# A change to a kernel

A Trainium2 kernel in Tile for eight cores. Each change is traced through the code before it is run; then its result is given, and at the end why.

## The inputs

From the reference program:

~~~python
D_MODEL = 1024
BATCH = 1
SEQ = 1024
DEPTH = 2
N_MIXERS = 2
EXPAND = 2
D_INNER = EXPAND * D_MODEL
A_CHUNK = 128
A_GROUPS = 8
A_GROUP_DIM = D_INNER // A_GROUPS
B_HEADDIM = 64
B_HEADS = D_INNER // B_HEADDIM
B_GROUPS = 8
B_HEADS_PER_GROUP = B_HEADS // B_GROUPS
B_STATE = 128
B_CONV = 4
B_CHUNK = 128
B_GN = B_GROUPS * B_STATE
B_CONV_DIM = D_INNER + 2 * B_GN
B_IN_DIM = D_INNER + B_CONV_DIM + B_HEADS
N_A_LAYERS = (DEPTH + 1) // N_MIXERS
N_B_LAYERS = DEPTH // N_MIXERS
NORM_EPS = 1e-6
LN_EPS = 1e-5
kernel_name = "hybrid_sgu_ssd_interleaved"
_drawn_inputs = setup_float32
def setup_float32(seed: int = 0) -> dict:
    key = jax.random.key(0)
    ks = jax.random.split(key, 20)
    f32 = jnp.float32
    nA, nB = N_A_LAYERS, N_B_LAYERS
    x = jax.random.normal(ks[0], (BATCH, SEQ, D_MODEL), f32)
    norm_w = 1.0 + 0.02 * jax.random.normal(ks[1], (DEPTH, D_MODEL), f32)
    final_norm_w = 1.0 + 0.02 * jax.random.normal(ks[2], (D_MODEL,), f32)
    a_w_in = jax.random.normal(ks[3], (nA, D_MODEL, 3 * D_INNER), f32) * D_MODEL ** -0.5
    a_ln_w = 1.0 + 0.02 * jax.random.normal(ks[4], (nA, D_INNER), f32)
    a_ln_b = 0.02 * jax.random.normal(ks[5], (nA, D_INNER), f32)
    a_w_s = jax.random.normal(ks[6], (nA, A_GROUPS, A_CHUNK, A_CHUNK), f32) * A_CHUNK ** -0.5
    a_b_s = 1.0 + 0.1 * jax.random.normal(ks[7], (nA, A_GROUPS, A_CHUNK), f32)
    a_w_out = jax.random.normal(ks[8], (nA, D_INNER, D_MODEL), f32) * D_INNER ** -0.5
    b_w_in = jax.random.normal(ks[9], (nB, D_MODEL, B_IN_DIM), f32) * D_MODEL ** -0.5
    b_conv_w = jax.random.normal(ks[10], (nB, B_CONV, B_CONV_DIM), f32) * B_CONV ** -0.5
    b_conv_b = 0.02 * jax.random.normal(ks[11], (nB, B_CONV_DIM), f32)
    dt0 = jnp.exp(jax.random.uniform(ks[12], (nB, B_HEADS), f32, np.log(1e-3), np.log(1e-1)))
    b_dt_bias = dt0 + jnp.log(-jnp.expm1(-dt0))
    b_a_log = jnp.log(jax.random.uniform(ks[13], (nB, B_HEADS), f32, 1.0, 16.0))
    b_d_skip = 1.0 + 0.1 * jax.random.normal(ks[14], (nB, B_HEADS), f32)
    b_norm_w = 1.0 + 0.02 * jax.random.normal(ks[15], (nB, D_INNER), f32)
    b_w_out = jax.random.normal(ks[16], (nB, D_INNER, D_MODEL), f32) * D_INNER ** -0.5
    return {"x": x, "norm_w": norm_w, "final_norm_w": final_norm_w,
            "a_w_in": a_w_in, "a_ln_w": a_ln_w, "a_ln_b": a_ln_b, "a_w_s": a_w_s, "a_b_s": a_b_s,
            "a_w_out": a_w_out,
            "b_w_in": b_w_in, "b_conv_w": b_conv_w, "b_conv_b": b_conv_b, "b_dt_bias": b_dt_bias,
            "b_a_log": b_a_log, "b_d_skip": b_d_skip, "b_norm_w": b_norm_w, "b_w_out": b_w_out}
def setup_float32(seed=0):
    import zlib
    import numpy as np
    out = dict(_drawn_inputs(seed))
    spreads = {}
    factors = {'final_norm_w': 2.783,
     'a_ln_w': 7.191,
     'a_ln_b': 6.761,
     'b_conv_b': 3.19,
     'b_norm_w': 4.342}
    for name, (base, spread) in spreads.items():
        noise = np.random.default_rng([zlib.crc32(name.encode()), seed]).standard_normal(out[name].shape)
        drawn = base * np.exp(spread * noise) if base else spread * noise
        out[name] = __import__('jax').numpy.asarray(drawn.astype(out[name].dtype))
    for name, factor in factors.items():
        out[name] = (out[name] * factor).astype(out[name].dtype)
    return out
def setup_inputs():
    return {k: jnp.asarray(v).astype(jnp.bfloat16) for k, v in setup_float32(0).items()}
~~~

## The kernel

This version passes the check below.

~~~python
import concourse.bass as bass
from concourse import mybir
ALL = ("core_a", "core_b", "hbm")
BF = mybir.dt.bfloat16
F32 = mybir.dt.float32
AF = mybir.ActivationFunctionType
OP = mybir.AluOpType
ET = mybir.EngineType
AX = mybir.AxisListType
PIECES = [(0, 256), (256, 256), (512, 256), (768, 256)]
def input_shard_spec():
    return {
        "x": (None, ALL, None),
        "a_w_out": (None, None, ALL),
        "b_w_out": (None, None, ALL),
    }
def kernel(tc, ins, outs):
    nc = tc.nc
    out = outs[0]
    V, S, G, T = nc.vector, nc.scalar, nc.gpsimd, nc.tensor
    import contextlib
    with contextlib.ExitStack() as st:
        pool = st.enter_context(tc.sbuf_pool(name="sb", bufs=1))
        wk = st.enter_context(tc.sbuf_pool(name="wk", bufs=3))
        ps = st.enter_context(tc.psum_pool(name="ps", bufs=1))
        def sb(name, shape, dt=BF):
            return pool.tile(shape, dt, name=name)
        def pmm(w=512):
            t = ps.tile([128, 512], F32, name="mm", tag="mm", bufs=4)
            return t
        xt = sb("xt", [128, 1024])
        nc.sync.dma_start(out=xt[:, 0:512], in_=ins["x"][0][:, 0:512])
        nc.scalar.dma_start(out=xt[:, 512:1024], in_=ins["x"][0][:, 512:1024])
        nwr = sb("nwr", [8, 128])
        nc.scalar.dma_start(out=nwr[:], in_=ins["norm_w"][0].rearrange("(k p) -> k p", p=128))
        S.preload_act_table_set("natural_log_exp_and_others")
        pid = nc.sync.partition_id()
        Q = nc.sync
        wv = sb("wv", [128, 8, 256])
        wzu = sb("wzu", [128, 8, 512])
        wao = sb("wao", [128, 16, 128])
        wz = sb("wz", [128, 8, 260])
        wxb = sb("wxb", [128, 8, 512])
        fwb = sb("fwb", [128, 128])
        wbo = sb("wbo", [128, 16, 128])
        awin = ins["a_w_in"][0].rearrange("(k p) n -> p k n", p=128)
        bwin = ins["b_w_in"][0].rearrange("(k p) n -> p k n", p=128)
        Q.dma_start(out=wv[:], in_=awin[:, :, bass.ds(pid * 256 + 4096, 256)])
        stg = sb("stg", [32, 128])
        rows = {}
        nr = [0]
        def prow(name, ap, n, pat=None):
            rows[name] = nr[0]
            d = stg[nr[0]:nr[0] + n, :]
            Q.dma_start(out=d, in_=ap)
            nr[0] += n
        def two(ap):
            return ap.rearrange("(i p) -> i p", p=128)
        wsr = sb("wsr", [128, 128])
        Q.dma_start(out=wsr[:], in_=ins["a_w_s"][0, bass.ds(pid, 1)].rearrange("o t s -> (o t) s"))
        lnbb = sb("lnbb", [128, 256])
        Q.dma_start(out=lnbb[:], in_=ins["a_ln_b"][:, bass.ds(pid * 256, 256)].to_broadcast([128, 256]))
        bsr = sb("bsr", [1, 128])
        Q.dma_start(out=bsr[:], in_=ins["a_b_s"][0, bass.ds(pid, 1), :])
        prow("lnw", two(ins["a_ln_w"][0, bass.ds(pid * 256, 256)]), 2)
        prow("nw1", two(ins["norm_w"][1, bass.ds(pid * 128, 128)]), 1)
        for tap in range(4):
            prow(f"cwx{tap}", two(ins["b_conv_w"][0, tap, bass.ds(pid * 256, 256)]), 2)
        prow("cwB", ins["b_conv_w"][0, :, bass.ds(pid * 128 + 2048, 128)], 4)
        prow("cwC", ins["b_conv_w"][0, :, bass.ds(pid * 128 + 3072, 128)], 4)
        prow("cbx", two(ins["b_conv_b"][0, bass.ds(pid * 256, 256)]), 2)
        prow("cbB", two(ins["b_conv_b"][0, bass.ds(pid * 128 + 2048, 128)]), 1)
        prow("cbC", two(ins["b_conv_b"][0, bass.ds(pid * 128 + 3072, 128)]), 1)
        bnwb = sb("bnwb", [128, 256])
        NR = nr[0]
        Q.dma_start(out=wzu[:, :, 0:256], in_=awin[:, :, bass.ds(pid * 256, 256)])
        Q.dma_start(out=wzu[:, :, 256:512], in_=awin[:, :, bass.ds(pid * 256 + 2048, 256)])
        hv = sb("hv", [128, 3, 4])
        def loadsA():
            V.memset(wao[0:1, 0, 0:1], 0.0)
            V.memset(wz[0:1, 0, 0:1], 0.0)
            Q.dma_start(out=wao[:], in_=ins["a_w_out"][0].rearrange("(k p) n -> p k n", p=128))
            Q.dma_start(out=wz[:, :, 0:256], in_=bwin[:, :, bass.ds(pid * 256, 256)])
            Q.dma_start(out=wz[:, :, 256:260], in_=bwin[:, :, bass.ds(pid * 4 + 6144, 4)])
            for i, nme in enumerate(("b_dt_bias", "b_a_log", "b_d_skip")):
                Q.dma_start(out=hv[:, i, :], in_=ins[nme][:, bass.ds(pid * 4, 4)].to_broadcast([128, 4]))
        def loadsB(part):
            if part == 0:
                V.memset(wxb[0:1, 0, 256:512], 0.0)
                Q.dma_start(out=wxb[:, :, 256:384], in_=bwin[:, :, bass.ds(pid * 128 + 4096, 128)])
                Q.dma_start(out=wxb[:, :, 384:512], in_=bwin[:, :, bass.ds(pid * 128 + 5120, 128)])
            else:
                V.memset(wxb[0:1, 0, 0:256], 0.0)
                Q.dma_start(out=wxb[:, :, 0:256], in_=bwin[:, :, bass.ds(pid * 256 + 2048, 256)])
        def loadsC():
            V.memset(fwb[0:1, 0:1], 0.0)
            V.memset(wbo[0:1, 0, 0:1], 0.0)
            V.memset(bnwb[0:1, 0:1], 0.0)
            Q.dma_start(out=bnwb[:], in_=ins["b_norm_w"][:, bass.ds(pid * 256, 256)].to_broadcast([128, 256]))
            Q.dma_start(out=fwb[:], in_=ins["final_norm_w"][bass.ds(pid * 128, 128)].unsqueeze(0).to_broadcast([128, 128]))
            Q.dma_start(out=wbo[:], in_=ins["b_w_out"][0].rearrange("(k p) n -> p k n", p=128))
        ident = sb("ident", [128, 128])
        ones = sb("ones", [128, 128])
        um = sb("um", [128, 128])
        t1m = sb("t1m", [128, 128])
        mhalf = sb("mhalf", [128, 16], F32)
        V.memset(ones[:], 1.0)
        V.memset(mhalf[:], -0.5)
        eps6 = sb("eps6", [128, 1], F32)
        V.memset(eps6[:], 1e-6)
        G.affine_select(out=um[:], in_=ones[:], compare_op=OP.is_ge, fill=0.0, base=0, pattern=[[1, 128]], channel_multiplier=-1)
        G.affine_select(out=ident[:], in_=um[:], compare_op=OP.is_ge, fill=0.0, base=0, pattern=[[-1, 128]], channel_multiplier=1)
        G.affine_select(out=t1m[:], in_=ones[:], compare_op=OP.is_gt, fill=0.0, base=0, pattern=[[-1, 128]], channel_multiplier=1)
        def warm(n):
            wrm = pmm()
            for _ in range(n):
                T.matmul(wrm[:].rearrange("p (a b) -> p a b", a=4), ones[:], ones[:].unsqueeze(1).to_broadcast([128, 4, 128]), start=True, stop=True)
        warm(9)
        NP = len(PIECES)
        xnT = [sb(f"xnT{h}", [128, 8, 4, 128]) for h in range(2)]
        x2 = sb("x2", [128, 8, 128])
        stg_all = sb("stg_all", [128, 8, 8, 6], F32)
        gA = [sb(f"gA{p}", [128, 8, 2, n]) for p, (t0, n) in enumerate(PIECES)]
        hst = [sb(f"hst{p}", [128, 8, n // 128], F32) for p, (t0, n) in enumerate(PIECES)]
        late = [sb(f"late{p}", [128, 8 * (n // 128) * 130]) for p, (t0, n) in enumerate(PIECES)]
        hnP = [late[p][:, 0:8 * n].rearrange("p (r t) -> p r t", r=8) for p, (t0, n) in enumerate(PIECES)]
        gB = gA
        fin = [late[p][:].rearrange("p (r c d) -> p r c d", r=8, d=130) for p, (t0, n) in enumerate(PIECES)]
        shared = [x2, stg_all, *xnT, *gA, *hst, *late]
        with tc.collective(replica_groups=[list(range(8))], shared_outs=[t[:] for t in shared], sems=len(shared) + 4 * NP) as cc:
            semit = iter(cc.sems)
            def send(dst, src, pat, repeat=True):
                s = next(semit)
                kw = {"repeat": pat} if repeat else {"rearrange": pat}
                inc = cc.remote_dma_broadcast_einops(dst, src, remote_sem=s, **kw)
                cc.wait_inc(s, inc, acquire=[dst])
            def rsqrt(dst, src, n, scale, eps):
                t = wk.tile([128, 16], F32, name="rsq", tag="rsq", bufs=4)
                G.tensor_scalar(out=t[:, 0:n], in0=src, scalar1=scale, scalar2=eps, op0=OP.mult, op1=OP.add)
                G.tensor_tensor(out=dst, in0=t[:, 0:n], in1=mhalf[:, 0:n], op=OP.pow)
            with tc.manual_schedule(engines={ET.PE, ET.DVE, ET.Activation, ET.Pool}):
                program(locals())
def program(L):
    class N:
        pass
    o = N()
    o.__dict__.update(L)
    nc, tc, out, V, S, G, T, wk, ps, sb, pmm, send, rsqrt = (o.nc, o.tc, o.out, o.V, o.S, o.G, o.T, o.wk, o.ps, o.sb, o.pmm, o.send, o.rsqrt)
    xt, wv, wzu, wao, wz, wxb, wbo = o.xt, o.wv, o.wzu, o.wao, o.wz, o.wxb, o.wbo
    ident, ones, um, t1m = o.ident, o.ones, o.um, o.t1m
    xnT, x2, stg_all, gA, hst, hnP, gB, fin, rows = o.xnT, o.x2, o.stg_all, o.gA, o.hst, o.hnP, o.gB, o.fin, o.rows
    NP = len(PIECES)
    def bk(kind, shape, dt):
        w = 1024 if dt == BF else 512
        a = ps.tile([128, w], dt, name="bk" + kind, tag="bk" + kind, bufs=1)
        n = 1
        for d in shape[1:]:
            n *= d
        a = a[0:shape[0], 0:n]
        if len(shape) == 3:
            a = a.rearrange("p (a b) -> p a b", b=shape[2])
        return a
    eps6 = o.eps6
    sq = sb("sq", [128, 1024])
    ss = sb("ss", [128, 5], F32)
    S.activation(sq[:, 0:512], xt[:, 0:512], AF.Square, scale=1.0 / 32, accum_out=ss[:, 0:1])
    V.scalar_tensor_tensor(out=sq[:, 512:1024], in0=xt[:, 512:1024], scalar=1.0 / 1024, in1=xt[:, 512:1024], op0=OP.mult, op1=OP.mult, accum_out=ss[:, 1:2])
    S.activation(ss[:, 2:3], ss[:, 0:1], AF.Identity, bias=eps6[:])
    S.activation(ss[:, 3:4], ss[:, 1:2], AF.Ln, bias=ss[:, 2:3])
    S.activation(ss[:, 4:5], ss[:, 3:4], AF.Exp, scale=-0.5)
    xn = sb("xn", [128, 1024])
    xnl = [sb(f"xnl{h}", [128, 512]) for h in range(2)]
    for h in range(2):
        V.tensor_scalar(out=xn[:, h * 512:(h + 1) * 512], in0=xt[:, h * 512:(h + 1) * 512], scalar1=ss[:, 4:5], scalar2=None, op0=OP.mult)
    tpn = bk('st', [128, 8], BF)
    T.transpose(tpn, o.nwr[:], ident[0:8, 0:8])
    nw0 = sb("nw0", [128, 8])
    V.tensor_copy(nw0[:], tpn)
    for h in range(2):
        tp = bk(('sm', 'tr')[h], [128, 512], BF)
        for k in range(4):
            T.transpose(tp[:, k * 128:(k + 1) * 128], xn[:, (h * 4 + k) * 128:(h * 4 + k + 1) * 128], ident[:])
        for j in (0, 2):
            xq = xnl[h][:].rearrange("p (k t) -> p k t", k=4)[:, j:j + 2]
            V.tensor_tensor(out=xq, in0=tp.rearrange("p (k t) -> p k t", k=4)[:, j:j + 2], in1=nw0[:, h * 4 + j:h * 4 + j + 2].unsqueeze(2).to_broadcast([128, 2, 128]), op=OP.mult)
            send(xnT[h][:, :, j:j + 2, :], xq, "R p k t -> S p R k t")
    send(x2[:], xt[:].rearrange("p (s d) -> p s d", s=8), "R p S d -> S p R d", repeat=False)
    NR = o.NR
    tpw = bk('y', [128, 128], BF)
    T.transpose(tpw, o.wsr[:], ident[:])
    wsT = sb("wsT", [128, 128])
    V.tensor_tensor(out=wsT[:], in0=tpw, in1=um[:], op=OP.mult)
    Ct = sb("Ct", [128, 2, 128])
    for i in range(2):
        cps = bk(('sm', 'st')[i], [128, 128], F32)
        T.matmul(cps, o.lnbb[:, i * 128:(i + 1) * 128], wsT[:], start=True, stop=False)
        T.matmul(cps, ones[0:1, :], o.bsr[:], start=False, stop=True)
        S.copy(Ct[:, i, :], cps)
    vraw = sb("vraw", [128, 8, 256])
    vhat = sb("vhat", [128, 8, 256])
    st_l = sb("st_l", [128, 8, 6], F32)
    def vmm(p, b, ks):
        for c_ in range(2):
            for k in ks:
                T.matmul(p[:, c_ * 256:(c_ + 1) * 256], xnT[k // 4][:, b * 2 + c_, k % 4, :], wv[:, k, :], start=(k == 0 and c_ == 0), stop=(k == 7), skip_group_check=True)
    def vev(p, b):
        for c_ in range(2):
            V.bn_stats(st_l[:, b * 2 + c_, :], p[:, c_ * 256:(c_ + 1) * 256])
        S.copy(vraw[:, 2 * b:2 * b + 2, :], p[:].rearrange("p (c d) -> p c d", c=2))
    o.warm(2)
    pv_ = [pmm() for _ in range(4)]
    for ks in ((0, 1), (2, 3)):
        for b in range(4):
            vmm(pv_[b], b, ks)
    def pv(name, i=0):
        c = rows[name] + i
        return prm[:, c:c + 1]
    dg = sb("dg", [128, 4, 4, 128])
    def mkdg(ct):
        for tap in range(4):
            col = pv(f"cwx{tap}", ct) if ct < 2 else pv("cwB" if ct == 2 else "cwC", tap)
            V.tensor_scalar(out=dg[:, ct, tap, :], in0=ident[:], scalar1=col, scalar2=None, op0=OP.mult)
    prm = sb("prm", [128, NR], F32)
    for b in range(4):
        vmm(pv_[b], b, range(4, 8))
        vev(pv_[b], b)
        if b == 2:
            tps = bk('tr', [128, NR], BF)
            T.transpose(tps, o.stg[0:NR, :], ident[0:NR, 0:NR])
    send(stg_all[:], st_l[:], "R p c s -> S p R c s")
    S.preload_act_table(AF.Silu)
    o.loadsA()
    V.tensor_copy(prm[:], tps)
    mkdg(0)
    mkdg(1)
    mv = sb("mv", [128, 8, 2], F32)
    rv = sb("rv", [128, 8], F32)
    def lnf(p):
        for c in (2 * p, 2 * p + 1):
            V.bn_aggr(mv[:, c, :], stg_all[:, :, c, :])
        rsqrt(rv[:, 2 * p:2 * p + 2], mv[:, 2 * p:2 * p + 2, 1], 2, 1.0, 1e-5)
        for c in (2 * p, 2 * p + 1):
            V.tensor_scalar(out=vhat[:, c, :], in0=vraw[:, c, :], scalar1=mv[:, c, 0:1], scalar2=rv[:, c:c + 1], op0=OP.subtract, op1=OP.mult)
    zus = {}
    def zu(p):
        t0, n = PIECES[p]
        c0, ncn = t0 // 128, n // 128
        zs = wk.tile([128, 2, n], BF, name="zsA", tag="zsA", bufs=2)
        us = wk.tile([128, 2, n], BF, name="usA", tag="usA", bufs=2)
        zus[p] = us
        qs = []
        for ct in range(4):
            q = pmm()
            qs.append(q)
            for k in range(8):
                T.matmul(q[:, 0:n].rearrange("p (c t) -> p c t", t=128), wzu[:, k, ct * 128:(ct + 1) * 128], xnT[k // 4][:, c0:c0 + ncn, k % 4, :], start=(k == 0), stop=(k == 7))
            if ct < 2:
                S.activation(zs[:, ct, :], q[:, 0:n], AF.Silu)
            else:
                V.tensor_tensor(out=us[:, ct - 2, :], in0=q[:, 0:n], in1=zs[:, ct - 2, :], op=OP.mult)
    def mix(p):
        t0, n = PIECES[p]
        c0, ncn = t0 // 128, n // 128
        us = zus[p]
        gsrc = wk.tile([128, 2, n], BF, name="gsA", tag="gsA", bufs=3)
        for i in range(2):
            q = pmm()
            for c in range(ncn):
                T.matmul(q[:, c * 128:(c + 1) * 128], vhat[:, c0 + c, i * 128:(i + 1) * 128], wsT[:], start=True, stop=True)
            m = wk.tile([128, n], BF, name="mA", tag="mA", bufs=2)
            V.scalar_tensor_tensor(out=m[:].rearrange("p (c t) -> p c t", t=128), in0=q[:, 0:n].rearrange("p (c t) -> p c t", t=128), scalar=pv("lnw", i), in1=Ct[:, i, :].unsqueeze(1).to_broadcast([128, ncn, 128]), op0=OP.mult, op1=OP.add)
            V.tensor_tensor(out=gsrc[:, i, :], in0=m[:], in1=us[:, i, :], op=OP.mult)
        send(gA[p][:], gsrc[:], "R p i t -> S p R i t")
    hb = sb("hb", [128, 1024])
    hsqs, hrs, Rbs = {}, {}, {}
    def aout(p):
        t0, n = PIECES[p]
        c0, ncn = t0 // 128, n // 128
        q = pmm()
        for c in range(ncn):
            T.matmul(q[:, c * 128:(c + 1) * 128], x2[:, c0 + c, :], ident[:], start=(c == 0), stop=False, skip_group_check=True)
        for k in range(16):
            T.matmul(q[:, 0:n], wao[:, k, :], gA[p][:, k // 2, k % 2, :], start=False, stop=(k == 15), skip_group_check=True)
        hw = wk.tile([128, n], BF, name="hw", tag="hw", bufs=2)
        V.tensor_scalar(out=hw[:], in0=q[:, 0:n], scalar1=pv("nw1"), scalar2=None, op0=OP.mult)
        hsq = wk.tile([128, n], BF, name="hsq", tag="hsq", bufs=2)
        S.activation(hsq[:], q[:, 0:n], AF.Square)
        S.copy(hb[:, t0:t0 + n], q[:, 0:n])
        hsqs[p] = hsq
        send(hnP[p], hw[:], "R p t -> S p R t")
    def hsum(p):
        t0, n = PIECES[p]
        ncn = n // 128
        sp = bk('sm', [128, 4], F32)
        for c in range(ncn):
            T.matmul(sp[:, c:c + 1], hsqs[p][:, c * 128:(c + 1) * 128], ones[:, 0:1], start=True, stop=True)
        hl = wk.tile([128, 4], F32, name="hl", tag="hl", bufs=2)
        V.tensor_copy(hl[:, 0:ncn], sp[:, 0:ncn])
        send(hst[p][:], hl[:, 0:ncn], "R p c -> S p R c")
    def hrstd(p):
        t0, n = PIECES[p]
        ncn = n // 128
        hss = wk.tile([128, 4], F32, name="hss", tag="hss", bufs=2)
        V.tensor_reduce(out=hss[:, 0:ncn], in_=hst[p][:].rearrange("p r c -> p c r"), axis=AX.X, op=OP.add)
        hr = wk.tile([128, 4], F32, name="hr", tag="hr", bufs=4)
        rsqrt(hr[:, 0:ncn], hss[:, 0:ncn], ncn, 1.0 / 1024, 1e-6)
        hrs[p] = [hr, None]
    def hdg(p):
        t0, n = PIECES[p]
        hr = hrs[p][0]
        dgr = wk.tile([128, n], BF, name="dgr", tag="dgr", bufs=2)
        for c in range(n // 128):
            V.tensor_scalar(out=dgr[:, c * 128:(c + 1) * 128], in0=ident[:], scalar1=hr[:, c:c + 1], scalar2=None, op0=OP.mult)
        hrs[p][1] = dgr
    def hR(p):
        t0, n = PIECES[p]
        rp = pmm()
        T.matmul(rp[:, 0:n], ones[:], hrs[p][1][:], start=True, stop=True)
        Rb = wk.tile([128, n], F32, name="Rb", tag="Rb", bufs=2)
        S.copy(Rb[:], rp[:, 0:n])
        Rbs[p] = Rb
    def bconst():
        hvf = sb("hvf", [128, 3, 4], F32)
        V.tensor_copy(hvf[:], o.hv[:])
        dsk = sb("dsk", [128, 2], F32)
        for i in range(2):
            G.tensor_copy(dsk[0:64, i:i + 1], hvf[0:64, 2, 2 * i:2 * i + 1])
            G.tensor_copy(dsk[64:128, i:i + 1], hvf[64:128, 2, 2 * i + 1:2 * i + 2])
        dgD = sb("dgD", [128, 2, 128])
        for i in range(2):
            G.tensor_scalar(out=dgD[:, i, :], in0=ident[:], scalar1=dsk[:, i:i + 1], scalar2=None, op0=OP.mult)
        o.hvf, o.dgD = hvf, dgD
    lnf(0)
    zu(0)
    mix(0)
    o.loadsB(0)
    lnf(1)
    zu(1)
    mix(1)
    o.loadsB(1)
    mkdg(2)
    lnf(2)
    bconst()
    zu(2)
    mix(2)
    lnf(3)
    mkdg(3)
    aout(0)
    zu(3)
    hsum(0)
    mix(3)
    aout(1)
    hrstd(0)
    hdg(0)
    aout(2)
    hsum(1)
    hR(0)
    hvf, dgD = o.hvf, o.dgD
    pre = sb("pre", [128, 4, 1028])
    V.memset(pre[:, :, 0:3], 0.0)
    prev = sb("prev", [128, 256], F32)
    prevb = sb("prevb", [128, 256])
    prevb7 = sb("prevb7", [128, 256])
    one1 = sb("one1", [128, 1], F32)
    V.memset(one1[:], 1.0)
    nA = sb("nA", [128, 4], F32)
    st = [dict() for _ in range(NP)]
    chs = [dict() for _ in range(8)]
    def zdt(p, c):
        D = st[p]
        if c == 0:
            D["z"] = wk.tile([128, 2, 256], BF, name="zB", tag="zB", bufs=2)
            D["zr"] = wk.tile([128, 2, 256], BF, name="zr", tag="zr", bufs=2)
            D["dtr"] = wk.tile([128, 2, 4], F32, name="dtr", tag="dtr", bufs=2)
        q = pmm()
        for k in range(8):
            T.matmul(q[:, 0:260], hnP[p][:, k, c * 128:(c + 1) * 128], wz[:, k, :], start=(k == 0), stop=(k == 7))
        rc = hrs[p][0][:, c:c + 1]
        V.scalar_tensor_tensor(out=D["dtr"][:, c, :], in0=q[:, 256:260], scalar=rc, in1=hvf[:, 0, :], op0=OP.mult, op1=OP.add)
        S.activation(D["zr"][:, c, :], q[:, 0:256], AF.Copy, scale=rc)
    def dts(p):
        D = st[p]
        m4 = 8
        def w4(name, k=1, dt=F32):
            return wk.tile([128, m4 * k], dt, name=name, tag=name, bufs=2)
        dflat = D["dtr"][:].rearrange("p c j -> p (c j)")
        if p == 0:
            S.activation(nA[:], hvf[:, 1, :], AF.Exp)
            V.tensor_scalar(out=nA[:], in0=nA[:], scalar1=-1.0, scalar2=None, op0=OP.mult)
        na = w4("na")
        V.scalar_tensor_tensor(out=na[:], in0=dflat, scalar=-1.0, in1=dflat, op0=OP.mult, op1=OP.min)
        e1 = w4("e1")
        S.activation(e1[:], na[:], AF.Exp)
        l1 = w4("l1")
        S.activation(l1[:], e1[:], AF.Ln, bias=1.0)
        D["dtp"] = dtp = w4("dtp", 2)
        V.scalar_tensor_tensor(out=dtp[:, 0:m4], in0=dflat, scalar=0.0, in1=l1[:], op0=OP.max, op1=OP.add)
        dA = w4("dA")
        V.tensor_tensor(out=dA[:].rearrange("p (c j) -> p c j", j=4), in0=dtp[:, 0:m4].rearrange("p (c j) -> p c j", j=4), in1=nA[:].unsqueeze(1).to_broadcast([128, 2, 4]), op=OP.mult)
        D["dAh"] = dAh = w4("dAh", 1, BF)
        D["dAl"] = dAl = w4("dAl", 1, BF)
        V.tensor_copy(dAh[:], dA[:])
        V.tensor_tensor(out=dAl[:], in0=dA[:], in1=dAh[:], op=OP.subtract)
        D["sr"] = []
        for c in range(2):
            sr = wk.tile([128, 4, 128], BF, name="sr", tag="sr", bufs=4)
            G.tensor_tensor(out=sr[:], in0=um[:].unsqueeze(1).to_broadcast([128, 4, 128]), in1=dAh[:, c * 4:c * 4 + 4].unsqueeze(2).to_broadcast([128, 4, 128]), op=OP.mult)
            D["sr"].append(sr)
    def dcs(p):
        D = st[p]
        cs = bk("sm", [128, 3, 8], F32)
        for h, dAx in enumerate((D["dAh"], D["dAl"])):
            for i, Lm in enumerate((um, t1m, ones)):
                T.matmul(cs[:, i, :], Lm[:], dAx[:], start=(h == 0 and i == 0), stop=(h == 1), skip_group_check=True)
        ec = wk.tile([128, 3, 8], F32, name="ec", tag="ec", bufs=2)
        S.activation(ec[:], cs, AF.Exp)
        D["ec"] = ec
    def dtp2(p):
        D = st[p]
        V.tensor_tensor(out=D["dtp"][:, 8:16], in0=D["dtp"][:, 0:8], in1=D["ec"][:, 1, :], op=OP.mult)
    def dseg(p, c):
        D = st[p]
        if c == 0:
            D["dec"] = wk.tile([128, 2, 4, 128], BF, name="dec", tag="dec", bufs=2)
        sg = pmm()
        T.matmul(sg[:], t1m[:], D["sr"][c][:].rearrange("p j l -> p (j l)"), start=True, stop=True)
        S.activation(D["dec"][:, c].rearrange("p j l -> p (j l)"), sg[:], AF.Exp)
    def xmm(p, cts):
        t0, n = PIECES[p]
        for ct in cts:
            q = pmm()
            for k in range(8):
                T.matmul(q[:, 0:n], wxb[:, k, ct * 128:(ct + 1) * 128], hnP[p][:, k, :], start=(k == 0), stop=(k == 7))
            V.tensor_tensor(out=pre[:, ct, 3 + t0:3 + t0 + n], in0=q[:, 0:n], in1=Rbs[p][:], op=OP.mult)
    def conv(p, cts):
        t0, n = PIECES[p]
        D = st[p]
        if "xc" not in D:
            D["xc"] = wk.tile([128, 4, n], BF, name="xc", tag="xc", bufs=2)
        xc = D["xc"]
        for ct in cts:
            q2 = pmm()
            for tap in range(4):
                T.matmul(q2[:, 0:n], dg[:, ct, tap, :], pre[:, ct, t0 + tap:t0 + tap + n], start=(tap == 0), stop=(tap == 3))
            cb = pv("cbx", ct) if ct < 2 else pv("cbB" if ct == 2 else "cbC")
            S.activation(xc[:, ct, :], q2[:, 0:n], AF.Silu, bias=cb)
    def zsilu(p):
        S.activation(st[p]["z"][:], st[p]["zr"][:], AF.Silu)
    def set6():
        S.preload_act_table_set("natural_log_exp_and_others")
    def set18():
        S.preload_act_table(AF.Silu)
    def b4(ap):
        return ap.unsqueeze(2).to_broadcast([128, 4, 64])
    def r4(ap):
        return ap.rearrange("p (j d) -> p j d", j=4)
    def s1a(p):
        D = st[p]
        xc = D["xc"]
        cb = bk("sm", [128, 2, 128], F32)
        tb = bk("y", [128, 2, 128], BF)
        for c in range(2):
            T.matmul(cb[:, c, :], xc[:, 2, c * 128:(c + 1) * 128], xc[:, 3, c * 128:(c + 1) * 128], start=True, stop=True)
        for c in range(2):
            T.transpose(tb[:, c, :], xc[:, 2, c * 128:(c + 1) * 128], ident[:])
        D["tb"] = tb
        cbm = wk.tile([128, 2, 128], BF, name="cbm", tag="cbm", bufs=1)
        V.tensor_tensor(out=cbm[:], in0=cb, in1=um[:].unsqueeze(1).to_broadcast([128, 2, 128]), op=OP.mult)
        D["wT"] = wT = wk.tile([128, 2, 4, 128], BF, name="wT", tag="wT", bufs=2)
        if p < NP - 1:
            V.tensor_tensor(out=wT[:], in0=D["dec"][:], in1=cbm[:].unsqueeze(2).to_broadcast([128, 2, 4, 128]), op=OP.mult)
        else:
            for c, E in ((0, V), (1, G)):
                E.tensor_tensor(out=wT[:, c], in0=D["dec"][:, c], in1=cbm[:, c].unsqueeze(1).to_broadcast([128, 4, 128]), op=OP.mult)
    def s1b(p):
        D = st[p]
        xc = D["xc"]
        tp = bk("st", [128, 2, 256], BF)
        for c in range(2):
            for i in range(2):
                T.transpose(tp[:, c, i * 128:(i + 1) * 128], xc[:, i, c * 128:(c + 1) * 128], ident[:])
        D["xtok"] = xtok = wk.tile([128, 2, 128], BF, name="xtok", tag="xtok", bufs=2)
        S.copy(xtok[:], D["tb"])
        D["xd"] = xd = wk.tile([128, 2, 2, 256], BF, name="xd", tag="xd", bufs=2)
        for c in range(2):
            dp = D["dtp"][:].rearrange("p (a m) -> p a m", a=2)[:, :, c * 4:c * 4 + 4]
            V.tensor_tensor(out=xd[:, c].rearrange("p a (j d) -> p a j d", j=4), in0=r4(tp[:, c, 0:256]).unsqueeze(1).to_broadcast([128, 2, 4, 64]), in1=dp.unsqueeze(3).to_broadcast([128, 2, 4, 64]), op=OP.mult)
        D["g"] = wk.tile([128, 2, 256], BF, name="g", tag="g", bufs=2)
        D["gs"] = wk.tile([128, 4], F32, name="gs", tag="gs", bufs=2)
        D["gn"] = wk.tile([128, 2, 256], BF, name="gn", tag="gn", bufs=2)
    def s0(cg):
        p, c = cg // 2, cg % 2
        if 0 < cg < 7:
            G.tensor_tensor(out=r4(prev[:]), in0=r4(prev[:]), in1=b4(st[p]["ec"][:, 2, c * 4:c * 4 + 4]), op=OP.mult)
    def stmm(p):
        D = st[p]
        D["stp"] = stp = bk("st" if p < NP - 1 else "sm", [128, 2, 256], F32)
        for c in range(2 if p < NP - 1 else 1):
            T.matmul(stp[:, c, :], D["xtok"][:, c, :], D["xd"][:, c, 1, :], start=True, stop=True)
    def ymm(cg):
        p, c = cg // 2, cg % 2
        D = st[p]
        sl = slice(c * 128, (c + 1) * 128)
        xc, xd, wT = D["xc"], D["xd"], D["wT"]
        D["y%d" % c] = y = bk("tr" if c and cg < 7 else "y", [128, 512], F32) if cg < 7 else pmm()
        for j in range(4):
            T.matmul(y[:, j * 64:(j + 1) * 64], wT[:, c, j, :], xd[:, c, 0, j * 64:(j + 1) * 64], start=(j == 0), stop=False, skip_group_check=True)
        for i in range(2):
            T.matmul(y[:, i * 128:(i + 1) * 128], xc[:, i, sl], dgD[:, i, :], start=False, stop=True, skip_group_check=True)
        if cg == 7:
            return
        yoff(cg)
    def yoff(cg):
        p, c = cg // 2, cg % 2
        D = st[p]
        if cg > 0:
            T.matmul(D["y%d" % c][:, 256:512], D["xc"][:, 3, c * 128:(c + 1) * 128], (prevb if cg < 7 else prevb7)[:], start=False, stop=True, skip_group_check=True)
    def prevup(cg):
        p, c = cg // 2, cg % 2
        stp = st[p]["stp"]
        if cg == 6:
            V.tensor_tensor(out=prevb7[:], in0=prev[:], in1=stp[:, c, :], op=OP.add)
            return
        if cg == 0:
            V.tensor_copy(prev[:], stp[:, c, :])
        else:
            V.tensor_tensor(out=prev[:], in0=prev[:], in1=stp[:, c, :], op=OP.add)
        S.copy(prevb[:], prev[:])
    def yev(cg, mid=None):
        p, c = cg // 2, cg % 2
        D = st[p]
        y, ec = D["y%d" % c], D["ec"]
        g = D["g"][:, c, :]
        if cg > 0:
            yo = wk.tile([128, 256], F32, name="yo", tag="yo", bufs=2)
            V.tensor_tensor(out=r4(yo[:]), in0=r4(y[:, 256:512]), in1=b4(ec[:, 0, c * 4:c * 4 + 4]), op=OP.mult)
            if mid is not None:
                mid()
            yb = wk.tile([128, 256], BF, name="yb", tag="yb", bufs=2)
            V.tensor_tensor(out=yb[:], in0=yo[:], in1=y[:, 0:256], op=OP.add)
            V.tensor_tensor(out=g, in0=yb[:], in1=D["z"][:, c, :], op=OP.mult)
        else:
            V.tensor_tensor(out=g, in0=y[:, 0:256], in1=D["z"][:, c, :], op=OP.mult)
    def sqs(cg):
        p, c = cg // 2, cg % 2
        D = st[p]
        gq = wk.tile([128, 256], BF, name="gq", tag="gq", bufs=2)
        g = D["g"][:, c, :]
        if c and cg < 7:
            V.scalar_tensor_tensor(out=gq[:], in0=g, scalar=1.0, in1=g, op0=OP.mult, op1=OP.mult, accum_out=D["gs"][:, c:c + 1])
        else:
            S.activation(gq[:], g, AF.Square, accum_out=D["gs"][:, c:c + 1])
    def lrsqrt(dst, src, n, scale):
        t = wk.tile([128, 16], F32, name="lrs", tag="lrs", bufs=4)
        S.activation(t[:, 0:n], src, AF.Ln, scale=scale, bias=eps6[:])
        S.activation(dst, t[:, 0:n], AF.Exp, scale=-0.5)
    def grs(p, cs):
        D = st[p]
        c0, c1 = cs[0], cs[-1] + 1
        dst, src = D["gs"][:, 2 + c0:2 + c1], D["gs"][:, c0:c1]
        if p < NP - 1:
            rsqrt(dst, src, c1 - c0, 1.0 / 256, 1e-6)
        else:
            lrsqrt(dst, src, c1 - c0, 1.0 / 256)
    def gnorm(cg):
        p, c = cg // 2, cg % 2
        D = st[p]
        V.scalar_tensor_tensor(out=D["gn"][:, c, :], in0=D["g"][:, c, :], scalar=D["gs"][:, 2 + c:3 + c], in1=o.bnwb[:], op0=OP.mult, op1=OP.mult)
    def s4(p, cs):
        D = st[p]
        m = len(cs)
        c0, c1 = cs[0], cs[-1] + 1
        if c0 == 0:
            D["gsrc"] = wk.tile([128, 2, 256], BF, name="gsB", tag="gsB", bufs=2)
        tg = bk("tr", [128, 2, m * 128], BF)
        for c in cs:
            for i in range(2):
                T.transpose(tg[:, i, (c - c0) * 128:(c - c0 + 1) * 128], D["gn"][:, c, i * 128:(i + 1) * 128], ident[:])
        sl = slice(c0 * 128, c1 * 128)
        if p == NP - 1 and c0 == 0:
            V.tensor_copy(D["gsrc"][:, :, sl], tg)
        else:
            S.copy(D["gsrc"][:, :, sl], tg)
        send(gB[p][:, :, :, sl], D["gsrc"][:, :, sl], "R p i t -> S p R i t")
    def bout(p, c, ks=range(16)):
        t0, n = PIECES[p]
        D = st[p]
        if ks[0] == 0:
            if c == 0:
                D["msg"] = wk.tile([128, 2, 130], BF, name="msg", tag="msg", bufs=2)
            D["bq%d" % c] = q = pmm()
            T.matmul(q[:, 0:128], hb[:, t0 + c * 128:t0 + (c + 1) * 128], ident[:], start=True, stop=False)
        q = D["bq%d" % c]
        for k in ks:
            T.matmul(q[:, 0:128], gB[p][:, k // 2, k % 2, c * 128:(c + 1) * 128], wbo[:, k, :], start=False, stop=(k == 15))
    def bev(p, c, part=2):
        msg, q = st[p]["msg"], st[p]["bq%d" % c]
        if part != 1:
            V.tensor_tensor(out=msg[:, c, 0:128], in0=q[:, 0:128], in1=o.fwb[:], op=OP.mult)
        if part == 0:
            return
        fq = wk.tile([128, 128], BF, name="fq", tag="fq", bufs=2)
        S.activation(fq[:], q[:, 0:128], AF.Square, accum_out=msg[:, c, 128:130].bitcast(F32))
    def bsend(p, cs=(0, 1)):
        c0, c1 = cs[0], cs[-1] + 1
        send(fin[p][:, :, c0:c1, :].bitcast(F32), st[p]["msg"][:, c0:c1, :].bitcast(F32), "R p c d -> S p R c d")
    def finA(p, cs=(0, 1), act=True):
        fss = wk.tile([128, 4], F32, name="fss", tag="fss", bufs=4)
        k = len(cs)
        c0, c1 = cs[0], cs[-1] + 1
        V.tensor_reduce(out=fss[:, 0:k].unsqueeze(2), in_=fin[p][:, :, c0:c1, 128:130].bitcast(F32).rearrange("p r c o -> p c (r o)"), axis=AX.X, op=OP.add)
        fr = wk.tile([128, 4], F32, name="fr", tag="fr", bufs=4)
        for i, c in enumerate(cs):
            st[p]["fr%d" % c] = fr[:, i:i + 1]
        if act:
            lrsqrt(fr[:, 0:k], fss[:, 0:k], k, 1.0 / 1024)
        else:
            rsqrt(fr[:, 0:k], fss[:, 0:k], k, 1.0 / 1024, 1e-6)
    def finB(p, cs=(0, 1)):
        t0, n = PIECES[p]
        for i, c in enumerate(cs):
            ot = wk.tile([128, 8, 128], BF, name="ot", tag="ot", bufs=6)
            V.tensor_scalar(out=ot[:], in0=fin[p][:, :, c, 0:128], scalar1=st[p]["fr%d" % c], scalar2=None, op0=OP.mult)
            nc.sync.dma_start(out=out[0, t0 + c * 128:t0 + (c + 1) * 128, :], in_=ot[:].rearrange("p r d -> p (r d)"))
    set6()
    for p in range(NP):
        a = 2 * (p - 1)
        q = p - 1
        if p == 0 or p > 2:
            zdt(p, 0)
        zdt(p, 1)
        dts(p)
        if p == 0:
            aout(3)
        xmm(p, (2, 3))
        if p == 1:
            o.loadsC()
        if p:
            stmm(q)
            ymm(a)
            prevup(a)
            yev(a)
            sqs(a)
        else:
            hrstd(1)
            hsum(2)
        xmm(p, (0,))
        dcs(p)
        if p:
            s0(a + 1)
        else:
            hsum(3)
        if p == NP - 1:
            finA(0, act=False)
        dseg(p, 0)
        if p:
            ymm(a + 1)
        dseg(p, 1)
        if p:
            prevup(a + 1)
        set18()
        if p:
            yev(a + 1)
            if p == NP - 1:
                s0(2 * p)
                sqs(a + 1)
                grs(q, (0, 1))
        else:
            hdg(1)
            hrstd(2)
        xmm(p, (1,))
        if 0 < p < NP - 1:
            sqs(a + 1)
        dtp2(p)
        if 0 < p < NP - 1:
            grs(q, (0, 1))
        conv(p, (2, 3))
        if p == NP - 1:
            finB(0)
        if p:
            gnorm(a)
            gnorm(a + 1)
        else:
            hR(1)
            hdg(2)
            hrstd(3)
        conv(p, (0, 1))
        if p == NP - 1:
            s1a(p)
        if p == NP - 1:
            bout(p - 2, 0, range(8))
        elif p > 1:
            bout(p - 2, 0)
        else:
            zdt(p + 1, 0)
        if p == NP - 1:
            s1b(p)
            bout(p - 2, 0, range(8, 16))
            s4(q, (0, 1))
        else:
            if p:
                s4(q, (0, 1))
            if p > 1:
                bev(p - 2, 0)
            s1a(p)
            s1b(p)
        zsilu(p)
        set6()
        if p < NP - 1:
            s0(2 * p)
        if p == 0:
            hR(2)
            hdg(3)
        if p == 1:
            hR(3)
        if p == 2:
            bout(p - 2, 1)
            bev(p - 2, 1)
            bsend(p - 2)
    stmm(3)
    ymm(6)
    ymm(7)
    bout(1, 1, range(8))
    prevup(6)
    yoff(7)
    bout(1, 1, range(8, 16))
    yev(6, lambda: bev(1, 0))
    sqs(6)
    grs(3, (0,))
    yev(7, lambda: bev(1, 1))
    bsend(1)
    o.warm(3)
    sqs(7)
    gnorm(6)
    s4(3, (0,))
    bout(2, 0)
    grs(3, (1,))
    gnorm(7)
    s4(3, (1,))
    bev(2, 0)
    bout(2, 1)
    bev(2, 1)
    bsend(2)
    finA(1)
    o.warm(1)
    bout(3, 0)
    bev(3, 0)
    bsend(3, (0,))
    finB(1, (0,))
    bout(3, 1)
    bev(3, 1)
    bsend(3, (1,))
    finB(1, (1,))
    finA(2)
    finB(2)
    finA(3, (0,))
    finB(3, (0,))
    finA(3, (1,))
    finB(3, (1,))
~~~

## The check

Each version is built for the chip and then run in the instruction-level simulator with its race detector on. The run must end, and the outputs must be finite and agree with the reference within bounds. A version can fail by a data race, a semaphore race, a deadlock, NaN or inf, wrong values, a read of memory that it has not written, or a refusal by the build. The simulator fills memory that was never written with NaN and refuses most reads of bytes that still belong to an earlier tile. Tile gives a tile its slot at its first write; tiles of one tag take their slots in the order in which the code first writes them, while other ready work may be reordered; a deadlock over slots is found when the kernel is built. The race detector takes semaphore waits and drains, with what follows from them, as order. Queue order serves between TensorE's matmuls and transposes, except in the row-tile case below; on another engine it does not order a compute instruction's write after an earlier compute instruction's read, whatever the distance. It also counts as data races, when nothing orders them, two engines on one PSUM bank and 32-partition quadrant, reads included; two matmuls from different row tiles of one tiling mode into one bank and quadrant; and two Pool instructions in which different Q7 cores both read or both write the same 16 partitions, the cores being counted from each operand's start partition. A wait on an engine's compute instruction covers its earlier compute instructions. Most reads of SBUF or PSUM bytes last written under another tensor's name are refused, padding included.

## Change 1, to the kernel above

~~~diff
--- before.py
+++ after.py
@@ -161,7 +161,7 @@
             a = a.rearrange("p (a b) -> p a b", b=shape[2])
         return a
     eps6 = o.eps6
-    sq = sb("sq", [128, 1024])
+    sq = wk.tile([128, 8, 128], BF, name="ot", tag="ot", bufs=6)[:].rearrange("p a b -> p (a b)")
     ss = sb("ss", [128, 5], F32)
     S.activation(sq[:, 0:512], xt[:, 0:512], AF.Square, scale=1.0 / 32, accum_out=ss[:, 0:1])
     V.scalar_tensor_tensor(out=sq[:, 512:1024], in0=xt[:, 512:1024], scalar=1.0 / 1024, in1=xt[:, 512:1024], op0=OP.mult, op1=OP.mult, accum_out=ss[:, 1:2])
@@ -316,7 +316,7 @@
         t0, n = PIECES[p]
         rp = pmm()
         T.matmul(rp[:, 0:n], ones[:], hrs[p][1][:], start=True, stop=True)
-        Rb = wk.tile([128, n], F32, name="Rb", tag="Rb", bufs=2)
+        Rb = wk.tile([128, n], F32, name="Rb", tag="Rb", bufs=4)
         S.copy(Rb[:], rp[:, 0:n])
         Rbs[p] = Rb
     def bconst():
@@ -383,7 +383,8 @@
         m4 = 8
         def w4(name, k=1, dt=F32):
             return wk.tile([128, m4 * k], dt, name=name, tag=name, bufs=2)
-        dflat = D["dtr"][:].rearrange("p c j -> p (c j)")
+        D["w4"] = w4
+        D["dflat"] = dflat = D["dtr"][:].rearrange("p c j -> p (c j)")
         if p == 0:
             S.activation(nA[:], hvf[:, 1, :], AF.Exp)
             V.tensor_scalar(out=nA[:], in0=nA[:], scalar1=-1.0, scalar2=None, op0=OP.mult)
@@ -393,6 +394,10 @@
         S.activation(e1[:], na[:], AF.Exp)
         l1 = w4("l1")
         S.activation(l1[:], e1[:], AF.Ln, bias=1.0)
+        D["l1"] = l1
+    def dtsB(p):
+        D = st[p]
+        m4, w4, dflat, l1 = 8, D["w4"], D["dflat"], D["l1"]
         D["dtp"] = dtp = w4("dtp", 2)
         V.scalar_tensor_tensor(out=dtp[:, 0:m4], in0=dflat, scalar=0.0, in1=l1[:], op0=OP.max, op1=OP.add)
         dA = w4("dA")
@@ -401,6 +406,9 @@
         D["dAl"] = dAl = w4("dAl", 1, BF)
         V.tensor_copy(dAh[:], dA[:])
         V.tensor_tensor(out=dAl[:], in0=dA[:], in1=dAh[:], op=OP.subtract)
+    def dtsC(p):
+        D = st[p]
+        dAh = D["dAh"]
         D["sr"] = []
         for c in range(2):
             sr = wk.tile([128, 4, 128], BF, name="sr", tag="sr", bufs=4)
@@ -444,6 +452,32 @@
                 T.matmul(q2[:, 0:n], dg[:, ct, tap, :], pre[:, ct, t0 + tap:t0 + tap + n], start=(tap == 0), stop=(tap == 3))
             cb = pv("cbx", ct) if ct < 2 else pv("cbB" if ct == 2 else "cbC")
             S.activation(xc[:, ct, :], q2[:, 0:n], AF.Silu, bias=cb)
+    def pcw(ct, tap):
+        return pv("cwB" if ct == 2 else "cwC", tap)
+    def convB(p, part):
+        t0, n = PIECES[p]
+        if part == 0:
+            st[p]["cvB"] = acc = wk.tile([128, n], F32, name="cvB", tag="cvB", bufs=1)
+            V.tensor_scalar(out=acc[:], in0=pre[:, 2, t0:t0 + n], scalar1=pcw(2, 0), scalar2=None, op0=OP.mult)
+        acc = st[p]["cvB"]
+        for tap in ((1,), (2, 3))[part]:
+            V.scalar_tensor_tensor(out=acc[:], in0=pre[:, 2, t0 + tap:t0 + tap + n], scalar=pcw(2, tap), in1=acc[:], op0=OP.mult, op1=OP.add)
+    def convC(p, part):
+        t0, n = PIECES[p]
+        if part == 0:
+            st[p]["cvC"] = pr = wk.tile([128, 4, n], F32, name="cvC", tag="cvC", bufs=1)
+            for tap in range(4):
+                G.tensor_tensor(out=pr[:, tap], in0=pre[:, 3, t0 + tap:t0 + tap + n], in1=pcw(3, tap).to_broadcast([128, n]), op=OP.mult)
+            return
+        pr = st[p]["cvC"]
+        G.tensor_tensor(out=pr[:, 0:2], in0=pr[:, 0:2], in1=pr[:, 2:4], op=OP.add)
+        G.tensor_tensor(out=pr[:, 0], in0=pr[:, 0], in1=pr[:, 1], op=OP.add)
+    def silBC(p):
+        D = st[p]
+        n = PIECES[p][1]
+        D["xc"] = xc = wk.tile([128, 4, n], BF, name="xc", tag="xc", bufs=2)
+        S.activation(xc[:, 2, :], D["cvB"][:], AF.Silu, bias=pv("cbB"))
+        S.activation(xc[:, 3, :], D["cvC"][:, 0], AF.Silu, bias=pv("cbC"))
     def zsilu(p):
         S.activation(st[p]["z"][:], st[p]["zr"][:], AF.Silu)
     def set6():
@@ -623,100 +657,130 @@
             V.tensor_scalar(out=ot[:], in0=fin[p][:, :, c, 0:128], scalar1=st[p]["fr%d" % c], scalar2=None, op0=OP.mult)
             nc.sync.dma_start(out=out[0, t0 + c * 128:t0 + (c + 1) * 128, :], in_=ot[:].rearrange("p r d -> p (r d)"))
     set6()
-    for p in range(NP):
+    zdt(0, 0)
+    zdt(0, 1)
+    dts(0)
+    dtsB(0)
+    dtsC(0)
+    aout(3)
+    xmm(0, (2, 3))
+    hrstd(1)
+    hsum(2)
+    convB(0, 0)
+    dcs(0)
+    xmm(0, (0,))
+    hsum(3)
+    convC(0, 0)
+    convB(0, 1)
+    hdg(1)
+    zdt(1, 0)
+    zdt(1, 1)
+    dts(1)
+    dseg(0, 0)
+    dseg(0, 1)
+    dtsB(1)
+    hrstd(2)
+    convC(0, 1)
+    xmm(0, (1,))
+    hrstd(3)
+    dtsC(1)
+    set18()
+    dtp2(0)
+    hR(1)
+    silBC(0)
+    hdg(2)
+    conv(0, (0, 1))
+    hR(2)
+    hdg(3)
+    s1a(0)
+    zsilu(0)
+    s1b(0)
+    hR(3)
+    set6()
+    for p in (1, 2):
         a = 2 * (p - 1)
         q = p - 1
-        if p == 0 or p > 2:
-            zdt(p, 0)
-        zdt(p, 1)
-        dts(p)
-        if p == 0:
-            aout(3)
-        xmm(p, (2, 3))
+        zdt(p + 1, 0)
+        stmm(q)
+        ymm(a)
+        prevup(a)
         if p == 1:
             o.loadsC()
-        if p:
-            stmm(q)
-            ymm(a)
-            prevup(a)
-            yev(a)
-            sqs(a)
-        else:
-            hrstd(1)
-            hsum(2)
-        xmm(p, (0,))
+        s0(a + 1)
+        yev(a)
+        xmm(p, (2, 3))
+        sqs(a)
         dcs(p)
-        if p:
-            s0(a + 1)
-        else:
-            hsum(3)
-        if p == NP - 1:
-            finA(0, act=False)
+        ymm(a + 1)
+        prevup(a + 1)
+        convC(p, 0)
+        zdt(p + 1, 1)
+        yev(a + 1)
+        dts(p + 1)
+        sqs(a + 1)
         dseg(p, 0)
-        if p:
-            ymm(a + 1)
         dseg(p, 1)
-        if p:
-            prevup(a + 1)
         set18()
-        if p:
-            yev(a + 1)
-            if p == NP - 1:
-                s0(2 * p)
-                sqs(a + 1)
-                grs(q, (0, 1))
-        else:
-            hdg(1)
-            hrstd(2)
-        xmm(p, (1,))
-        if 0 < p < NP - 1:
-            sqs(a + 1)
+        convB(p, 0)
+        dtsB(p + 1)
+        grs(q, (0, 1))
+        convB(p, 1)
+        s0(2 * p)
+        convC(p, 1)
+        xmm(p, (0, 1))
+        dtsC(p + 1)
         dtp2(p)
-        if 0 < p < NP - 1:
-            grs(q, (0, 1))
-        conv(p, (2, 3))
-        if p == NP - 1:
-            finB(0)
-        if p:
-            gnorm(a)
-            gnorm(a + 1)
-        else:
-            hR(1)
-            hdg(2)
-            hrstd(3)
+        gnorm(a)
+        gnorm(a + 1)
+        zsilu(p)
+        silBC(p)
+        if p > 1:
+            bout(p - 2, 0)
         conv(p, (0, 1))
-        if p == NP - 1:
-            s1a(p)
-        if p == NP - 1:
-            bout(p - 2, 0, range(8))
-        elif p > 1:
-            bout(p - 2, 0)
-        else:
-            zdt(p + 1, 0)
-        if p == NP - 1:
-            s1b(p)
-            bout(p - 2, 0, range(8, 16))
-            s4(q, (0, 1))
-        else:
-            if p:
-                s4(q, (0, 1))
-            if p > 1:
-                bev(p - 2, 0)
-            s1a(p)
-            s1b(p)
-        zsilu(p)
-        set6()
-        if p < NP - 1:
-            s0(2 * p)
-        if p == 0:
-            hR(2)
-            hdg(3)
-        if p == 1:
-            hR(3)
-        if p == 2:
+        if p > 1:
+            bev(p - 2, 0)
+        s4(q, (0, 1))
+        if p > 1:
             bout(p - 2, 1)
+        s1a(p)
+        s1b(p)
+        if p > 1:
             bev(p - 2, 1)
             bsend(p - 2)
+        set6()
+    stmm(2)
+    ymm(4)
+    prevup(4)
+    s0(5)
+    yev(4)
+    xmm(3, (2, 3))
+    sqs(4)
+    dcs(3)
+    ymm(5)
+    prevup(5)
+    dseg(3, 0)
+    dseg(3, 1)
+    yev(5)
+    sqs(5)
+    grs(2, (0, 1))
+    finA(0, act=False)
+    s0(6)
+    xmm(3, (0,))
+    set18()
+    xmm(3, (1,))
+    dtp2(3)
+    gnorm(4)
+    gnorm(5)
+    conv(3, (2, 3))
+    s4(2, (0, 1))
+    conv(3, (0, 1))
+    zsilu(3)
+    s1a(3)
+    finB(0)
+    bout(1, 0, range(8))
+    s1b(3)
+    bout(1, 0, range(8, 16))
+    set6()
     stmm(3)
     ymm(6)
     ymm(7)
~~~

### Trace

1. Hunks in order.
- `sq` leaves pool `sb` (2048 B) and becomes a tile of tag `ot` (bufs=6), viewed as [128,1024].
- `Rb` goes from bufs=2 to bufs=4 (1024 B each).
- `dts` is cut into `dts`, `dtsB` and `dtsC`; `w4`, `dflat` and `l1` travel in `D`.
- New `pcw`, `convB` (DVE, tag `cvB`, F32 [128,256], bufs=1), `convC` (Pool, tag `cvC`, F32 [128,4,256], bufs=1) and `silBC` (ACT, allocates `xc`).
- The main loop is unrolled into a prologue (piece 0, with the `zdt`/`dts` work of piece 1), a loop over p=1,2, and a tail for piece 3.

2. Space. Pool `sb` per partition, without `sq`: weights `wv` 4096, `wzu` 8192, `wao` 4096, `wz` 4160, `wxb` 8192, `wbo` 4096, `fwb` 256; `xt`/`nwr` 2304; `stg`, `wsr`, `lnbb`, `bsr`, `bnwb`, `hv` 1816; masks and constants 1092; shared `xnT` 16384, `x2` 2048, `stg_all` 1536, `gA` 32768, `hst` 256, `late` 16640; the `program` tiles `ss` through `nA` about 30476. Sum: 138408.

3. Pool `wk`: tags up to `hsq` 10496; `hl`/`hss`/`hr` 130 (rounded up); `dgr` 1024; `Rb` 4096; `zB`+`zr` 4096; `dtr` and the `w4` tiles 512; `sr` 4096; `ec` 192; `dec`+`xc` 8192; `cbm` 512; `wT` 4096; `xtok` 1024; `xd` 4096; `g`/`gs`/`gn` 4128; `yo`/`yb`/`gq` 4096; `lrs`/`gsB` 2304; `msg`/`fq`/`fss`/`fr` 1680; `ot` 12288; `cvB`+`cvC` 5120. Sum: about 72178. Together 210586; padding small tiles to 32 B adds about 550, giving about 211136. The Trainium skill's SBUF page gives 224 − 16 = about 208 KiB, or 212992. About 1.8 KiB remains. Had `sq` stayed in `sb`, the total would be over. It fits, narrowly; any hidden builder constant is not visible.

4. `sq` in tag `ot`. Both writes (`S.activation(sq[:, 0:512]...`, the DVE write to the other half) come at the start, and nothing reads it. Eight `finB` tiles follow over six slots; each reuse waits only for an output DMA issued earlier. The flat view of [128,8,128] is contiguous, 1024 elements. Closed.

5. Do the split parts keep their dataflow? `dts(p)` makes `l1`, `dtsB(p)` makes `dtp`, `dAh`, `dAl`, `dtsC(p)` makes `sr`. Consumers: `dcs(0)` and `dseg(0,·)` follow all three in the prologue. For piece 1, `dtsB(1)`/`dtsC(1)` are in the prologue and `dcs(1)` in loop p=1. For piece 2 they are in p=1, with `dcs(2)` in p=2. For piece 3 they are in p=2, with `dcs(3)` in the tail. Every `dtp2(p)` follows its `dcs(p)`. Closed by the call order.

6. Could early allocation deadlock on slots? With manual order on four engines, a cycle needs a tile's first write to precede in program order, or to be in the same instruction as, an access to the tile it displaces.
- `dtr(2)` at the start of p=1 displaces `dtr(0)`, last read in `dtsB(0)`; `dtr(3)` at the start of p=2 displaces `dtr(1)`, last read in `dtsB(1)`, prologue.
- `zr(2)` waits for `zsilu(0)`; `zr(3)` for `zsilu(1)`. `zB(2)` at `zsilu(2)` waits for `yev(0)` and `yev(1)`, done in p=1.
- `dtp(2)` in `dtsB(2)` waits for `s1b(0)`; `dtp(3)` for `s1b(1)`. `dAh(3)` waits for `dcs(1)`, in p=1.
- `sr`, four slots: the `dtsC(2)` pair waits for `dseg(0,·)`; the `dtsC(3)` pair for `dseg(1,·)`, earlier.
- `ec(2)` in p=2 waits for `s0(1)` and `yev(1)` in p=1; `ec(3)` in the tail for `yev(3)` in p=2.
- `xc(2)` waits for `ymm(1)`; `xc(3)`, created in `conv(3,(2,3))`, for `ymm(3)`.
- `cvB`/`cvC`, one slot: `convC(1,0)` and `convB(1,0)` follow `silBC(0)`; p=2 follows `silBC(1)`.
- `dgr`, two slots: `hdg(2)` follows `hR(0)`, and `hdg(3)` follows `hR(1)`. Four `Rb` tiles have four slots, so the early `hR(3)` waits for nothing.
No cycle in these tags.

7. PSUM. `mm` has four slots. In p=2 `bout(0,0)` holds one over the two `conv` tiles and is read by `bev(0,0)`; `bout(0,1)` then holds one across `s1a`/`s1b`, which use named banks. At the tail `bq0`, `y7` and `bq1` are three. Named banks: `hsum(2)`, `dcs(0)`, `hsum(3)`, `cb` take `sm` in turn, each evacuated at once. `tb` on `y` is read by the `xtok` copy before `ymm(a)` writes `y`; `yev(a)` precedes the next `tb`. `stp` on `st` is finished by `prevup(a+1)` before the next `s1b`; `tr` passes from `ymm(a+1)` through `yev(a+1)` to `s4`. The tail keeps that order for 4 and 5, then 6. Closed.

8. Is the recurrence intact? p=1: `prevup(0)`, `s0(1)`, `ymm(1)`, `prevup(1)`, `s0(2)`. p=2: `ymm(2)`, `prevup(2)`, `s0(3)`, `ymm(3)`, `prevup(3)`, `s0(4)`. Tail: `prevup(4)`, `s0(5)`, `ymm(5)`, `prevup(5)`, `s0(6)`, later `prevup(6)`. Each decay comes between the right two updates, with its `ec` made: `s0(2)` after `dcs(1)`, `s0(4)` after `dcs(2)`, `s0(6)` after `dcs(3)`. `yoff` reads `prevb` before the following copy replaces it.

9. New convolution. `convB` part 0 does taps 0 and 1, part 1 taps 2 and 3; `convC` makes four products, then adds 0+2 and 1+3, then both. Tap columns are `cwB`/`cwC` + tap, the ones `mkdg` used. For p=0 tap 3 reads columns 3..258; `xmm(0,(2,3))` wrote exactly those and the memset wrote 0..2. For p=1, 256..514 comes from `xmm(0)` and `xmm(1)`. `silBC` fills `xc` rows 2 and 3 and `conv(p,(0,1))` rows 0 and 1 before `s1a`. Nothing unwritten is read.

10. Legality. The `convC` operands are all SBUF, so the Trainium skill's ban on Pool in PSUM is not touched; all start at partition 0 over 128 partitions, so each Q7 core keeps to its own 16. Mixed bf16 and F32 inputs on Pool: the ordinary elementwise path computes in fp32. Odd bf16 offsets in `pre` are element-aligned. The in-place adds use identical output and input patterns.

11. Activation sets: `dts(0)`, `dts(1)`, `dcs(0)` and `dseg(0,·)` come before `set18()`; from the first `set6()` on, all Silu calls sit between `set18()` and `set6()`; in p=1,2 `dts(p+1)` precedes `set18()`. In the tail `grs(2)` and `finA(0, act=False)` use the Pool power, so they need no table.

12. Remote buffers. `gB[0]` overwrites `gA[0]`: a core's `s4(0)` depends on `hnP[0]` from every core, each sent after that core's `aout(0)` reads. `fin[0]` overwrites `hnP[0]`: `bsend(0)` needs `gB[0]` from every core, each following that core's `zdt(0)` and `xmm(0)`. These chains are data chains, unchanged by the reordering. Sends stay 28 against 32 semaphores.

13. Forecast: no fault was found. The riskiest access is the `cvC` tile, by its 4 KiB and single slot; the slot closes with `silBC(p)` before the next `convC(·, 0)`, and the space closes with `sq` moved into `ot`. The narrow space margin is the main doubt.

Verdict before the run: it passes the check (chance of passing: 82 in 100).

### Result

The version passed the check.

## Why change 1 passed

A near version deadlocked:

~~~text
concourse.bass_interp.DeadlockException: Deadlock detected!
Tile Rb_1017 (needed by I-1018, InstTensorCopy from kernel.py::320) is waiting for a slot of tag 'Rb' (without tag= or offset=, a tile's tag is its name) of pool 'wk' (bufs=2); all of that tag's slots are held by Rb_964, Rb_986.
If the tiles on a line above must be live at the same time, raise bufs= for their tag or give some of them another tag.
Core 0, ins I-1019, InstLoadActFuncSet from kernel.py::484 deadlocked waiting for instruction I-1018, InstTensorCopy from kernel.py::320 to start in instruction I-1019
[cut]
~~~

From that version to this one:

~~~diff
--- before.py
+++ after.py
@@ -162,5 +162,5 @@
         return a
     eps6 = o.eps6
-    sq = sb("sq", [128, 1024])
+    sq = wk.tile([128, 8, 128], BF, name="ot", tag="ot", bufs=6)[:].rearrange("p a b -> p (a b)")
     ss = sb("ss", [128, 5], F32)
     S.activation(sq[:, 0:512], xt[:, 0:512], AF.Square, scale=1.0 / 32, accum_out=ss[:, 0:1])
@@ -317,5 +317,5 @@
         rp = pmm()
         T.matmul(rp[:, 0:n], ones[:], hrs[p][1][:], start=True, stop=True)
-        Rb = wk.tile([128, n], F32, name="Rb", tag="Rb", bufs=2)
+        Rb = wk.tile([128, n], F32, name="Rb", tag="Rb", bufs=4)
         S.copy(Rb[:], rp[:, 0:n])
         Rbs[p] = Rb
~~~

The place most likely to break is the supply of `Rb` slots. The unrolled prologue runs `hR(1)`, `hR(2)` and `hR(3)` before the p=1 loop, on top of the earlier `hR(0)`. Piece 1's first read of its `Rb` is `xmm(1, (2, 3))`, inside that loop, and pieces 2 and 3 are read later still.

In the kernel before the change `hR(2)` also came after the last `xmm(0, ...)`, but `hR(3)` came only after the last `xmm(1, ...)`. Two slots were therefore enough.

Now `Rb` of piece 0 is released after `xmm(0, (1,))`, so `hR(2)` can take its slot. With two slots, `hR(3)` must wait for piece 1's reads. The last of those, in `xmm(p, (0, 1))` for p=1, wait for matmuls that come on TensorE after `yoff(1)`, which reads the `prevb` that ACT copies in `prevup(0)`. The manual order places that copy behind the waiting `S.copy(Rb[:], rp[:, 0:n])`, as it does all later ACT work, starting with the table load of `set6()`.

The near version's message says this: `Rb_1017` waits, `Rb_964` and `Rb_986` hold both slots, and the `InstLoadActFuncSet` stands behind the copy. That these three are pieces 3, 1 and 2 is likely, from the order. `bufs=4` gives every piece its own slot. The move of `sq` into tag `ot` frees 2048 bytes per partition, as many as the two added `Rb` slots take.

On a chip. No chip run of this version is shown, and a pass in the simulator leaves that open.

The trace in hindsight. The forecast was right. Step 6 decided it with "Four `Rb` tiles have four slots, so the early `hR(3)` waits for nothing". Step 9 holds: for p=0 `xmm(0, (2, 3))` writes columns 3..258 and the memset 0..2, which covers all four taps, and for p=1 columns 256..258 come from piece 0 and 259..514 from piece 1. Step 4's "only for an output DMA" overlooks the slot of `sq`, whose reuse waits for its two early writes; nothing turns on it. Steps 2 and 3 rest on padding and a limit that the printed code does not fix; the pass settles that the space sufficed.

To carry over. When manually scheduled work is moved earlier, count how many tiles of each tag are live before the first tile's last read, and compare with `bufs`, including reads that depend on work behind the waiting write on that write's engine.
